# A change to a kernel

A Trainium2 kernel in Tile. Each change is traced through the code before it is run; then its result is given, and at the end why.

## The reference

~~~python
import jax, jax.numpy as jnp
from jax import lax
import numpy as np
D_MODEL = 1024
BATCH = 1
SEQ = 2048
DEPTH = 1
D_MIX = D_MODEL
D_A = D_MIX // 2
D_B = D_MIX - D_A
CHUNK = 128
H_A = 4
HD_A = D_A // H_A
H_B = 4
HD_B = D_B // H_B
CONV_W = 31
D_FF = 4 * D_MODEL
IN_COLS = 2 * D_A + 2 * D_B
EPS = 1e-6
kernel_name = "hybrid_sgu_conformer_conv_block"
def rms_norm(x, g):
    xf = x.astype(jnp.float32)
    y = xf * lax.rsqrt(jnp.mean(xf * xf, axis=-1, keepdims=True) + EPS)
    return (y * g.astype(jnp.float32)).astype(x.dtype)
def layer_norm(x, g, b):
    xf = x.astype(jnp.float32)
    mu = jnp.mean(xf, axis=-1, keepdims=True)
    var = jnp.mean(jnp.square(xf - mu), axis=-1, keepdims=True)
    y = (xf - mu) * lax.rsqrt(var + EPS)
    return (y * g.astype(jnp.float32) + b.astype(jnp.float32)).astype(x.dtype)
def spatial_gating(u_a, v_a, ln_g, ln_b, w_s, b_s):
    bsz, seq, _ = u_a.shape
    u = jax.nn.gelu(u_a, approximate=False)
    v = layer_norm(jax.nn.gelu(v_a, approximate=False), ln_g, ln_b)
    v = v.reshape(bsz, seq // CHUNK, CHUNK, H_A, HD_A)
    mask = jnp.tril(jnp.ones((CHUNK, CHUNK), dtype=w_s.dtype))
    w = w_s * mask[None]
    mixed = jnp.einsum('hts,bcshd->bcthd', w, v)
    mixed = mixed + jnp.transpose(b_s)[None, None, :, :, None]
    return u * mixed.reshape(bsz, seq, D_A)
def conformer_conv(val_b, gate_b, conv_w, conv_b, ln_g, ln_b):
    bsz, seq, _ = val_b.shape
    g = val_b * jax.nn.sigmoid(gate_b)
    c = lax.conv_general_dilated(
        g, conv_w[:, None, :].astype(g.dtype),
        window_strides=(1,), padding=[(CONV_W - 1, 0)],
        dimension_numbers=('NWC', 'WIO', 'NWC'),
        feature_group_count=D_B)
    c = c + conv_b
    c = layer_norm(c.reshape(bsz, seq, H_B, HD_B),
                   ln_g.reshape(H_B, HD_B), ln_b.reshape(H_B, HD_B))
    return jax.nn.silu(c).reshape(bsz, seq, D_B)
def setup_inputs(seed: int = 0) -> dict:
    key = jax.random.key(seed)
    ks = jax.random.split(key, 20)
    f32 = jnp.float32
    nrm = lambda k, shape, scale: jax.random.normal(k, shape, f32) * scale
    return {
        "x": jax.random.normal(ks[0], (BATCH, SEQ, D_MODEL), f32),
        "norm1_g": 1.0 + nrm(ks[1], (DEPTH, D_MODEL), 0.05),
        "w_in": nrm(ks[2], (DEPTH, D_MODEL, IN_COLS), D_MODEL ** -0.5),
        "sgu_ln_g": 1.0 + nrm(ks[3], (DEPTH, D_A), 0.05),
        "sgu_ln_b": nrm(ks[4], (DEPTH, D_A), 0.02),
        "sgu_w": nrm(ks[5], (DEPTH, H_A, CHUNK, CHUNK), CHUNK ** -0.5),
        "sgu_b": 1.0 + nrm(ks[6], (DEPTH, H_A, CHUNK), 0.1),
        "conv_w": nrm(ks[7], (DEPTH, CONV_W, D_B), CONV_W ** -0.5),
        "conv_b": nrm(ks[8], (DEPTH, D_B), 0.02),
        "conv_ln_g": 1.0 + nrm(ks[9], (DEPTH, D_B), 0.05),
        "conv_ln_b": nrm(ks[10], (DEPTH, D_B), 0.02),
        "w_out": nrm(ks[11], (DEPTH, D_MIX, D_MODEL), D_MIX ** -0.5),
        "norm2_g": 1.0 + nrm(ks[12], (DEPTH, D_MODEL), 0.05),
        "w_ff1": nrm(ks[13], (DEPTH, D_MODEL, D_FF), D_MODEL ** -0.5),
        "w_ff2": nrm(ks[14], (DEPTH, D_FF, D_MODEL), D_FF ** -0.5),
        "final_g": 1.0 + nrm(ks[15], (D_MODEL,), 0.05),
    }
def reference(x, norm1_g, w_in, sgu_ln_g, sgu_ln_b, sgu_w, sgu_b, conv_w, conv_b,
              conv_ln_g, conv_ln_b, w_out, norm2_g, w_ff1, w_ff2, final_g):
    for l in range(DEPTH):
        h = rms_norm(x, norm1_g[l])
        proj = jnp.einsum('bsd,dc->bsc', h, w_in[l])
        u_a = proj[..., :D_A]
        v_a = proj[..., D_A:2 * D_A]
        val_b = proj[..., 2 * D_A:2 * D_A + D_B]
        gate_b = proj[..., 2 * D_A + D_B:]
        a_out = spatial_gating(u_a, v_a, sgu_ln_g[l], sgu_ln_b[l], sgu_w[l], sgu_b[l])
        b_out = conformer_conv(val_b, gate_b, conv_w[l], conv_b[l],
                               conv_ln_g[l], conv_ln_b[l])
        mix = jnp.concatenate([a_out, b_out], axis=-1)
        x = x + jnp.einsum('bsc,cd->bsd', mix, w_out[l])
        h = rms_norm(x, norm2_g[l])
        f = jnp.square(jax.nn.relu(jnp.einsum('bsd,df->bsf', h, w_ff1[l])))
        x = x + jnp.einsum('bsf,fd->bsd', f, w_ff2[l])
    return rms_norm(x, final_g)
_drawn_inputs = setup_inputs
def setup_inputs(seed=0):
    import zlib
    import numpy as np
    out = dict(_drawn_inputs(seed))
    spreads = {}
    factors = {'sgu_ln_g': 4.247,
     'sgu_ln_b': 24.792,
     'conv_b': 4.045,
     'conv_ln_b': 7.055,
     'conv_ln_g': 3.636,
     'sgu_b': 2.922}
    for name, (base, spread) in spreads.items():
        noise = np.random.default_rng([zlib.crc32(name.encode()), seed]).standard_normal(out[name].shape)
        drawn = base * np.exp(spread * noise) if base else spread * noise
        out[name] = __import__('jax').numpy.asarray(drawn.astype(out[name].dtype))
    for name, factor in factors.items():
        out[name] = (out[name] * factor).astype(out[name].dtype)
    return out
~~~

## The kernel

This version passes the check below. Lines that stand in the diff are not repeated here, as marked.

~~~python
from contextlib import ExitStack
import concourse.bass as bass
import concourse.tile as tile
from concourse import mybir
from concourse.masks import make_identity
from concourse._compat import with_exitstack
F32 = mybir.dt.float32
F32R = mybir.dt.float32r
BF16 = mybir.dt.bfloat16
AF = mybir.ActivationFunctionType
ALU = mybir.AluOpType
P = 128
D = 1024
S = 2048
NB = 4
TB = 512
KD = D // P
NF = 32
TAPS = 31
HALO = TAPS - 1
EPS = 1e-6
V_G1, V_G2, V_LNG, V_LNB, V_CB, V_CG, V_CBE = 0, 8, 16, 20, 24, 28, 32
V_FG = 36
V_CW = 44
NV = V_CW + 4 * TAPS
# ... lines 26 to 38 stand in the diff
    tc: tile.TileContext,
    x: bass.AP,
    xt: bass.AP,
    w_ct: bass.AP,
    w_v: bass.AP,
    w_o: bass.AP,
    w_1: bass.AP,
    w_2: bass.AP,
    sgu_wt: bass.AP,
    sgu_b: bass.AP,
    vecs: bass.AP,
# ... lines 50 to 55 stand in the diff
    act = ctx.enter_context(tc.tile_pool(name="act", bufs=A_SLOTS))
    resid = ctx.enter_context(tc.tile_pool(name="resid", bufs=8))
    gpool = ctx.enter_context(tc.tile_pool(name="gpool", bufs=G_SLOTS))
    t2 = ctx.enter_context(tc.tile_pool(name="t2", bufs=T_SLOTS))
    small = ctx.enter_context(tc.tile_pool(name="small", bufs=4))
    ps_mm = ctx.enter_context(tc.tile_pool(name="ps_mm", bufs=4, space=bass.MemoryType.PSUM))
    ps_cv = ctx.enter_context(tc.tile_pool(name="ps_cv", bufs=2, space=bass.MemoryType.PSUM))
# ... lines 63 to 72 stand in the diff
    def split(src, hi, lo):
        nc.scalar.copy(hi, src)
        nc.gpsimd.tensor_tensor(lo, src, hi.bitcast(F32), op=ALU.subtract)
# ... lines 76 to 454 stand in the diff
    import numpy as np
    import concourse.bacc as bacc
    from concourse.bass_utils import run_bass_kernel_spmd
    def c(a):
        return np.ascontiguousarray(a)
    xs = np.asarray(x)[0]
    wi, wo = np.asarray(w_in)[0], np.asarray(w_out)[0]
    w1, w2 = np.asarray(w_ff1)[0], np.asarray(w_ff2)[0]
    def cols(a):
        return np.asarray(a)[0].reshape(-1, P).T
    cw = np.asarray(conv_w)[0].reshape(TAPS, 4, P).transpose(2, 1, 0).reshape(P, 4 * TAPS)
    arrays = {
        "x": c(xs),
        "xt": c(xs.reshape(NB, TB, 4, 2, P).transpose(0, 2, 4, 3, 1)),
        "w_ct": c(wi.reshape(KD, P, 16, P).transpose(2, 1, 0, 3)),
        "w_v": c(wi[:, 512:1024].reshape(4, 2, P, 512).transpose(0, 2, 1, 3)),
        "w_o": c(wo.reshape(KD, P, KD, P).transpose(2, 1, 0, 3)),
        "w_1": c(w1.reshape(KD, P, NF, P).transpose(2, 1, 0, 3)),
        "w_2": c(w2.reshape(NF, P, D)),
        "sgu_wt": c(np.asarray(sgu_w)[0].transpose(0, 2, 1)),
        "sgu_b": c(np.asarray(sgu_b)[0]),
        "vecs": c(np.concatenate(
# ... lines 477 to 490 stand in the diff
~~~

## The check

Each version is built for the chip and then run in the instruction-level simulator with its race detector on. The run must end, and the outputs must be finite and agree with the reference within bounds. A version can fail by a data race, a semaphore race, a deadlock, NaN or inf, wrong values, a read of memory that it has not written, or a refusal by the build. The simulator fills memory that was never written with NaN and refuses most reads of bytes that still belong to an earlier tile. Tile gives a tile its slot at its first write; tiles of one tag take their slots in the order in which the code first writes them, while other ready work may be reordered; a deadlock over slots is found when the kernel is built. The race detector takes semaphore waits and drains, with what follows from them, as order. Queue order serves between TensorE's matmuls and transposes, except in the row-tile case below; on another engine it does not order a compute instruction's write after an earlier compute instruction's read, whatever the distance. It also counts as data races, when nothing orders them, two engines on one PSUM bank and 32-partition quadrant, reads included; two matmuls from different row tiles of one tiling mode into one bank and quadrant; and two Pool instructions in which different Q7 cores both read or both write the same 16 partitions, the cores being counted from each operand's start partition. A wait on an engine's compute instruction covers its earlier compute instructions. Most reads of SBUF or PSUM bytes last written under another tensor's name are refused, padding included.

## Change 1, to the kernel above

~~~diff
--- before.py
+++ after.py
@@ -26,13 +26,23 @@
 CH = 2
 W_SLOTS = 10
 R_SLOTS = 2
-A_SLOTS = 22
-G_SLOTS = 6
-T_SLOTS = 9
-AHEAD = 5
-BG = 7
-BG_F = 3
-CONV_LAG = 2
+A_SLOTS = 20
+G_SLOTS = 17
+T_SLOTS = 8
+AHEAD = 3
+LAG = 1.5
+class Clocked:
+    def __init__(self, engine, cost):
+        self.engine, self.cost, self.time = engine, cost, 0.0
+    def __getattr__(self, name):
+        op = getattr(self.engine, name)
+        def call(out, *args, **kwargs):
+            n = 1
+            for d in out.shape[1:]:
+                n *= d
+            self.time += self.cost(n)
+            return op(out, *args, **kwargs)
+        return call
 @with_exitstack
 def hybrid_block_kernel(
     ctx: ExitStack,
@@ -50,6 +60,8 @@
     out: bass.AP,
 ):
     nc = tc.nc
+    dve = Clocked(nc.vector, lambda n: 0.12 + n / 960.0)
+    pe = Clocked(nc.tensor, lambda n: n / 2400.0)
     const = ctx.enter_context(tc.tile_pool(name="const", bufs=1))
     wpool = ctx.enter_context(tc.tile_pool(name="wpool", bufs=W_SLOTS))
     rpool = ctx.enter_context(tc.tile_pool(name="rpool", bufs=R_SLOTS))
@@ -63,10 +75,14 @@
     ps_tp = ctx.enter_context(tc.tile_pool(name="ps_tp", bufs=2, space=bass.MemoryType.PSUM))
     def tmp(name, dtype=F32):
         return t2.tile([P, 512], dtype, tag="tmp", name=name)
+    def held(name):
+        return gpool.tile([P, HALO + TB], F32, tag="g", name=name)[:, :TB]
     def mm_tile(name):
         return ps_mm.tile([P, 512], F32, tag="mm", name=name)
     def tp_tile(name):
         return ps_tp.tile([P, 512], F32, tag="tp", name=name)
+    def tiny(name, n=4):
+        return small.tile([P, n], F32, tag=f"{name}{n}", name=name)
     def act_pair(name):
         return (act.tile([P, 1024], F32R, tag="act", name=f"{name}_hi"),
                 act.tile([P, 1024], F32R, tag="act", name=f"{name}_lo"))
@@ -76,379 +92,438 @@
     def halves(pair):
         return [(pair[0][:, a * 512:a * 512 + 512], pair[1][:, a * 512:a * 512 + 512])
                 for a in range(2)]
-    def mm3(ps, terms):
-        n = len(terms)
-        for i, ((lh, ll), (rh, rl)) in enumerate(terms):
-            nc.tensor.matmul(ps, lh, rh, start=(i == 0), stop=False)
-            nc.tensor.matmul(ps, lh, rl, start=False, stop=False)
-            nc.tensor.matmul(ps, ll, rh, start=False, stop=(i == n - 1))
-    def cut(hl, sl):
+    def mm3(ps, lhs, rhs, start, stop):
+        (lh, ll), (rh, rl) = lhs, rhs
+        pe.matmul(ps, lh, rh, start=start, stop=False)
+        pe.matmul(ps, lh, rl, start=False, stop=False)
+        pe.matmul(ps, ll, rh, start=False, stop=stop)
+    def blk(hl, k):
+        sl = slice(k * P, k * P + P)
         return hl[0][:, sl], hl[1][:, sl]
-    def blk(hl, k):
-        return cut(hl, slice(k * P, k * P + P))
     def col_ap(c):
         return w_ct[c].rearrange("p k c -> p (k c)")
-    stream = []
-    order_g = [c for j in range(4) for c in (12 + j, 8 + j)]
-    def plan_g():
-        stream.extend(col_ap(c) for c in order_g)
-    def plan_v():
-        stream.extend(w_v[kp].rearrange("p a c -> p (a c)") for kp in range(4))
-        stream.extend(col_ap(j) for j in range(4))
-    def plan_o():
-        stream.extend(w_o[d].rearrange("p k c -> p (k c)") for d in range(KD))
-    def plan_f():
-        for c in range(NF // CH):
-            stream.extend(w_1[c * CH + f].rearrange("p k c -> p (k c)") for f in range(CH))
-            stream.extend(w_2[c * CH + f] for f in range(CH))
-    loaded = []
+    stage_weights = {
+        "g": [col_ap(c) for j in range(4) for c in (12 + j, 8 + j)],
+        "v": [w_v[kp].rearrange("p a c -> p (a c)") for kp in range(4)]
+        + [col_ap(j) for j in range(4)],
+        "o": [w_o[d].rearrange("p k c -> p (k c)") for d in range(KD)],
+        "f": [ap for c in range(NF // CH) for ap in
+              [w_1[c * CH + f].rearrange("p k c -> p (k c)") for f in range(CH)]
+              + [w_2[c * CH + f] for f in range(CH)]],
+    }
+    stream = [ap for stage in "vgvgvgovgofoof" for ap in stage_weights[stage]]
+    raws, loaded = [], []
     taken = [0]
+    def load_w(n):
+        while len(raws) < min(n, len(stream)):
+            raw = rpool.tile([P, 1024], F32, tag="raw", name="raw")
+            nc.sync.dma_start(raw, stream[len(raws)])
+            raws.append(raw)
     def prefetch(n):
-        while len(loaded) < min(taken[0] + n, len(stream)):
+        while len(loaded) < min(n, len(stream)):
+            load_w(len(loaded) + 1)
             hi = wpool.tile([P, 1024], F32R, tag="w", name="w_hi")
             lo = wpool.tile([P, 1024], F32R, tag="w", name="w_lo")
-            raw = rpool.tile([P, 1024], F32, tag="raw", name="raw")
-            nc.sync.dma_start(raw, stream[len(loaded)])
-            split(raw, hi, lo)
+            split(raws[len(loaded)], hi, lo)
             loaded.append((hi, lo))
+            load_w(len(loaded) + R_SLOTS - 1)
     def next_w():
-        prefetch(AHEAD)
+        prefetch(taken[0] + 1 + AHEAD)
         taken[0] += 1
         return loaded[taken[0] - 1]
+    vec = const.tile([P, NV], F32, name="vec")
+    nc.sync.dma_start(vec, vecs)
     ident = const.tile([P, P], F32, name="ident")
     make_identity(nc, ident)
     ones = const.tile([P, P], F32, name="ones")
     nc.vector.memset(ones, 1.0)
     nhalf = const.tile([P, 1], F32, name="nhalf")
     nc.vector.memset(nhalf, -0.5)
-    vec = const.tile([P, NV], F32, name="vec")
-    nc.sync.dma_start(vec, vecs)
+    wt = const.tile([P, 4, P], F32, name="wt")
+    cbias = const.tile([P, 4, P], F32, name="cbias")
     def v(off, j):
         return vec[:, off + j:off + j + 1]
-    def rsqrt(dst, src, mul, ve):
-        nc.vector.tensor_scalar(ve, src, mul, EPS, op0=ALU.mult, op1=ALU.add)
-        nc.gpsimd.tensor_tensor(dst, ve, nhalf.to_broadcast(list(dst.shape)), op=ALU.pow)
+    def rsqrt(dst, src, mul):
+        ve = tiny("ve")
+        dve.tensor_scalar(ve, src, mul, EPS, op0=ALU.mult, op1=ALU.add)
+        nc.gpsimd.tensor_tensor(dst, ve, nhalf.to_broadcast([P, 4]), op=ALU.pow)
     waiting, chains, tails = [], [], []
-    def conv_chain(j, g, done):
+    def conv_chain(j, g, dst):
         acc = ps_cv.tile([P, 512], F32, tag="cv", name="acc")
-        cw = V_CW + j * TAPS
-        nc.vector.tensor_scalar(
-            acc, g[:, 0:TB], vec[:, cw:cw + 1], v(V_CB, j), op0=ALU.mult, op1=ALU.add)
-        yield
         c = None
-        for k in range(1, TAPS):
-            if k == TAPS - 1:
-                c = tmp("c")
-            nc.vector.scalar_tensor_tensor(
-                acc if c is None else c, g[:, k:k + TB], vec[:, cw + k:cw + k + 1], acc,
-                op0=ALU.mult, op1=ALU.add)
-            yield
-        tails.append([CONV_LAG, conv_tail(j, c, done)])
-    def conv_tail(j, c, done):
+        for k in range(TAPS):
+            cw = V_CW + j * TAPS + k
+            w = vec[:, cw:cw + 1]
+            if k == 0:
+                dve.tensor_scalar(acc, g[:, 0:TB], w, v(V_CB, j), op0=ALU.mult, op1=ALU.add)
+            else:
+                if k == TAPS - 1:
+                    c = tmp("c")
+                dve.scalar_tensor_tensor(
+                    acc if c is None else c, g[:, k:k + TB], w, acc, op0=ALU.mult, op1=ALU.add)
+            yield
+        tails.append([dve.time + LAG, conv_tail(j, c, dst)])
+    def conv_tail(j, c, dst):
         pt = tp_tile("ct")
         st = small.tile([P, 4, 6], F32, tag="st", name="st")
         mv = small.tile([P, 4, 2], F32, tag="mv", name="mv")
-        rs = small.tile([P, 4], F32, tag="rs", name="rs")
-        ve = small.tile([P, 4], F32, tag="ve", name="ve")
-        ch = tmp("ch")
-        for i in range(4):
-            nc.tensor.transpose(pt[:, i * P:(i + 1) * P], c[:, i * P:(i + 1) * P], ident)
-        for i in range(4):
-            nc.vector.bn_stats(st[:, i, :], pt[:, i * P:(i + 1) * P])
-            nc.vector.bn_aggr(mv[:, i, :], st[:, i, :])
-        rsqrt(rs, mv[:, :, 1], 1.0, ve)
-        for i in range(4):
-            nc.vector.tensor_scalar(
-                ch[:, i * P:(i + 1) * P], pt[:, i * P:(i + 1) * P], mv[:, i, 0:1], rs[:, i:i + 1],
-                op0=ALU.subtract, op1=ALU.mult)
-        yield
+        rs = tiny("rs")
+        for i in range(4):
+            pe.transpose(pt[:, i * P:(i + 1) * P], c[:, i * P:(i + 1) * P], ident)
+        for i in range(4):
+            dve.bn_stats(st[:, i, :], pt[:, i * P:(i + 1) * P])
+        for i in range(4):
+            dve.bn_aggr(mv[:, i, :], st[:, i, :])
+        rsqrt(rs, mv[:, :, 1], 1.0)
+        yield dve.time + 2 * LAG
+        for i in range(4):
+            dve.tensor_scalar(
+                c[:, i * P:(i + 1) * P], pt[:, i * P:(i + 1) * P], mv[:, i, 0:1],
+                rs[:, i:i + 1], op0=ALU.subtract, op1=ALU.mult)
+        yield dve.time + LAG
         pb = tp_tile("cb")
         for i in range(4):
-            nc.tensor.transpose(pb[:, i * P:(i + 1) * P], ch[:, i * P:(i + 1) * P], ident)
-        y = gpool.tile([P, HALO + TB], F32, tag="g", name="y")
-        nc.scalar.activation(y[:, :TB], pb, AF.Silu, scale=v(V_CG, j), bias=v(V_CBE, j))
-        done(j, y[:, :TB])
-    def step(n):
+            pe.transpose(pb[:, i * P:(i + 1) * P], c[:, i * P:(i + 1) * P], ident)
+        y = held("y")
+        nc.scalar.activation(y, pb, AF.Silu, scale=v(V_CG, j), bias=v(V_CBE, j))
+        dst[4 + j] = y
+        yield None
+    def background():
         for t in list(tails):
-            t[0] -= 1
-            if t[0] <= 0:
-                if next(t[1], 0) == 0:
+            if pe.time >= t[0]:
+                t[0] = next(t[1])
+                if t[0] is None:
                     tails.remove(t)
-        for _ in range(n):
+        while dve.time < pe.time:
             while len(chains) < 2 and waiting:
                 chains.append(waiting.pop(0))
             if not chains:
+                dve.time = pe.time
                 return
             ch = chains.pop(0)
             if next(ch, 0) != 0:
                 chains.append(ch)
-    def flush():
-        while waiting or chains or tails:
-            step(BG)
-    def norm1_stats(b):
-        ss = small.tile([P, 4], F32, tag="ss", name="ss1")
-        ve = small.tile([P, 4], F32, tag="ve", name="ve")
-        r1 = small.tile([P, 4], F32, tag="r1", name="r1")
-        for i in range(4):
-            xin = rpool.tile([P, 1024], F32, tag="raw", name="xin")
-            nc.sync.dma_start(xin, x[(4 * b + i) * P:(4 * b + i + 1) * P, :])
+    queue = []
+    def tick(n=2):
+        background()
+        while n and queue:
+            if next(queue[0], 0) == 0:
+                queue.pop(0)
+            else:
+                n -= 1
+    def drain():
+        while queue:
+            if next(queue[0], 0) == 0:
+                queue.pop(0)
+    def norm1(b, r):
+        ss = tiny("ss")
+        xin = []
+        def load(i):
+            xin.append(act.tile([P, 1024], F32, tag="act", name="xin"))
+            nc.sync.dma_start(xin[i], x[(4 * b + i) * P:(4 * b + i + 1) * P, :])
+        load(0)
+        for i in range(4):
+            if i < 3:
+                load(i + 1)
+            yield
             junk = t2.tile([P, 1024], BF16, tag="tmp", name="junk")
-            nc.scalar.activation(junk, xin, AF.Square, accum_out=ss[:, i:i + 1])
-        rsqrt(r1, ss, 1.0 / D, ve)
-        return r1
-    def spread(r):
+            nc.scalar.activation(junk, xin[i], AF.Square, accum_out=ss[:, i:i + 1])
+        rsqrt(r, ss, 1.0 / D)
+    def spread(r, ps):
+        dg = tmp("dg")
+        for i in range(4):
+            dve.tensor_scalar_mul(dg[:, i * P:(i + 1) * P], ident, r[:, i:i + 1])
+        yield
+        pe.matmul(ps, ones, dg, start=True, stop=True)
+    def make_h(b, h):
+        r = tiny("r1")
+        yield from norm1(b, r)
+        yield
         ps = tp_tile("rbc")
-        dg = tmp("dg")
-        for i in range(4):
-            nc.vector.tensor_scalar_mul(dg[:, i * P:(i + 1) * P], ident, r[:, i:i + 1])
-        nc.tensor.matmul(ps, ones, dg, start=True, stop=True)
-        return ps
-    def make_h(b):
-        ps = spread(norm1_stats(b))
-        h = []
+        yield from spread(r, ps)
+        hf = []
+        def load(k):
+            hf.append(tmp("hf"))
+            nc.sync.dma_start(hf[k], xt[b, k // 2, :, k % 2, :])
+        load(0)
+        for k in range(KD):
+            if k < KD - 1:
+                load(k + 1)
+            yield
+            if k % 2 == 0:
+                pair = halves(act_pair("h"))
+            dve.scalar_tensor_tensor(
+                hf[k], hf[k], v(V_G1, k), ps, op0=ALU.mult, op1=ALU.mult)
+            split(hf[k], *pair[k % 2])
+            h.append(pair[k % 2])
+    def split_mix(src, mix):
+        pair = None
+        for k in range(KD):
+            if k % 2 == 0:
+                pair = halves(act_pair("m"))
+            split(src[k], *pair[k % 2])
+            mix.append(pair[k % 2])
+            yield
+    def load_resid(b, xr):
         for kp in range(4):
-            for a, hl in enumerate(halves(act_pair("h"))):
-                hf = tmp("hf")
-                nc.sync.dma_start(hf, xt[b, kp, :, a, :])
-                nc.vector.scalar_tensor_tensor(
-                    hf, hf, v(V_G1, 2 * kp + a), ps, op0=ALU.mult, op1=ALU.mult)
-                split(hf, *hl)
-                h.append(hl)
-        return h
-    def proj_cols(h, name):
+            t = resid.tile([P, 1024], F32, tag="xr", name="xr")
+            tc.keep_in_program_order(
+                nc.sync.dma_start(t, xt[b, kp].rearrange("p a t -> p (a t)")))
+            xr += [t[:, 0:512], t[:, 512:1024]]
+            yield
+    def square_add(acc, src):
+        sq = tmp("sq")
+        nc.scalar.activation(sq, src, AF.Square)
+        if not acc:
+            acc.append(sq)
+        else:
+            nc.gpsimd.tensor_tensor(acc[0], acc[0], sq, op=ALU.add)
+    def rms(acc, ps):
+        yield
+        pc = tp_tile("ssum")
+        for i in range(4):
+            pe.matmul(pc[:, i:i + 1], acc[0][:, i * P:(i + 1) * P], ones[:, 0:1],
+                      start=True, stop=True)
+        r = tiny("r1")
+        rsqrt(r, pc[:, 0:4], 1.0 / D)
+        yield
+        yield from spread(r, ps)
+    def make_h2(xr, acc, ht):
+        ps = tp_tile("rbc2")
+        yield from rms(acc, ps)
+        for k in range(KD):
+            yield
+            if k % 2 == 0:
+                pair = halves(act_pair("h2"))
+            hf = tmp("hf")
+            dve.scalar_tensor_tensor(hf, xr[k], v(V_G2, k), ps, op0=ALU.mult, op1=ALU.mult)
+            split(hf, *pair[k % 2])
+            ht.append(pair[k % 2])
+    def finish(b, xr, acc):
+        ps = tp_tile("rbc3")
+        yield from rms(acc, ps)
+        for kp in range(4):
+            yield
+            o = act.tile([P, 1024], F32, tag="act", name="o")
+            for a in range(2):
+                dve.scalar_tensor_tensor(
+                    o[:, a * 512:a * 512 + 512], xr[2 * kp + a], v(V_FG, 2 * kp + a), ps,
+                    op0=ALU.mult, op1=ALU.mult)
+            nc.sync.dma_start(out[b, kp].rearrange("p a t -> p (a t)"), o)
+    def columns(h, name):
         w = next_w()
         ps = mm_tile(name)
-        mm3(ps, [(blk(w, k), h[k]) for k in range(KD)])
+        for k in range(KD):
+            mm3(ps, blk(w, k), h[k], k == 0, k == KD - 1)
         return ps
-    prev = [None] * 4
-    def stage_g(b, h, done):
+    halo = [None] * 4
+    def stage_g(b, h, dst, late, r_rows=None):
         for j in range(4):
-            pg = proj_cols(h, "pg")
+            pg = columns(h, "pg")
             sg = tmp("sg")
-            nc.scalar.activation(sg, pg, AF.Sigmoid)
-            step(BG)
-            pv = proj_cols(h, "pv")
+            if r_rows is None:
+                nc.scalar.activation(sg, pg, AF.Sigmoid)
+            else:
+                dve.tensor_tensor(sg, pg, r_rows, op=ALU.mult)
+                nc.scalar.activation(sg, sg, AF.Sigmoid)
+                nc.gpsimd.tensor_tensor(sg, sg, r_rows, op=ALU.mult)
+            if late:
+                late.pop()()
+            tick()
+            pv = columns(h, "pv")
             g = gpool.tile([P, HALO + TB], F32, tag="g", name="g")
             if b == 0:
                 nc.gpsimd.memset(g[:, :HALO], 0.0)
             else:
-                nc.gpsimd.tensor_copy(g[:, :HALO], prev[j])
-            nc.vector.tensor_tensor(g[:, HALO:], pv, sg, op=ALU.mult)
+                nc.gpsimd.tensor_copy(g[:, :HALO], halo[j])
+            dve.tensor_tensor(g[:, HALO:], pv, sg, op=ALU.mult)
             if b < NB - 1:
-                prev[j] = small.tile([P, HALO], F32, tag="halo", name="halo", bufs=8)
-                nc.gpsimd.tensor_copy(prev[j], g[:, TB:])
-            waiting.append(conv_chain(j, g, done))
-            step(BG)
-    written = set()
-    def new_mix():
-        return [None] * KD
-    def mix_part(mix, first):
-        for kp in range(2):
-            mix[first + 2 * kp:first + 2 * kp + 2] = halves(act_pair("m"))
-    def stage_v(b, h, mix):
+                halo[j] = small.tile([P, HALO], F32, tag="halo", name="halo", bufs=5)
+                nc.gpsimd.tensor_copy(halo[j], g[:, TB:])
+            waiting.append(conv_chain(j, g, dst))
+            tick()
+    def stage_v(b, h, dst, r=None):
         ps = [mm_tile("pvv") for _ in range(4)]
         for kp in range(4):
             w = halves(next_w())
             for i in range(4):
                 for a in range(2):
                     k = 2 * kp + a
-                    (lh, ll), (rh, rl) = cut(h[k], slice(i * P, i * P + P)), w[a]
-                    nc.tensor.matmul(ps[i], lh, rh, start=(k == 0), stop=False)
-                    nc.tensor.matmul(ps[i], lh, rl, start=False, stop=False)
-                    nc.tensor.matmul(ps[i], ll, rh, start=False, stop=(k == KD - 1))
-            step(BG)
-        vh = []
-        for i in range(4):
-            gv = tmp("gv")
-            nc.scalar.activation(gv, ps[i], AF.Gelu)
+                    mm3(ps[i], blk(h[k], i), w[a], k == 0, k == KD - 1)
+            tick()
+        mv = small.tile([P, 4, 2], F32, tag="mv", name="vmv")
+        rs = tiny("rs")
+        gv = []
+        for i in range(4):
+            gv.append(tmp("gv"))
+            nc.scalar.activation(
+                gv[i], ps[i], AF.Gelu, scale=1.0 if r is None else r[:, i:i + 1])
             st = small.tile([P, 6], F32, tag="vst", name="vst")
-            mv = small.tile([P, 2], F32, tag="vmv", name="vmv")
-            rs = small.tile([P, 1], F32, tag="vrs", name="vrs")
-            ve = small.tile([P, 1], F32, tag="vve", name="vve")
-            nc.vector.bn_stats(st, gv)
-            nc.vector.bn_aggr(mv, st)
-            rsqrt(rs, mv[:, 1:2], 1.0, ve)
-            vn = tmp("vn")
-            nc.vector.tensor_scalar(
-                vn, gv, mv[:, 0:1], rs, op0=ALU.subtract, op1=ALU.mult)
-            vh.append(vn)
-        mix_part(mix, 0)
-        late = []
+            dve.bn_stats(st, gv[i])
+            dve.bn_aggr(mv[:, i, :], st)
+        rsqrt(rs, mv[:, :, 1], 1.0)
+        r_rows = None
+        if r is not None:
+            pr = tp_tile("rbc")
+            for _ in spread(r, pr):
+                pass
+            r_rows = held("r_rows")
+            dve.tensor_copy(r_rows, pr)
         def gate(j, u):
             pm = tp_tile("sgu")
             for i in range(4):
-                nc.tensor.matmul(
-                    pm[:, i * P:(i + 1) * P], vh[i][:, j * P:(j + 1) * P], wt[:, j, :],
+                pe.matmul(
+                    pm[:, i * P:(i + 1) * P], gv[i][:, j * P:(j + 1) * P], wt[:, j, :],
                     start=True, stop=True)
             pm3 = pm.rearrange("p (c t) -> p c t", t=P)
-            nc.vector.scalar_tensor_tensor(
+            dve.scalar_tensor_tensor(
                 pm3, pm3, v(V_LNG, j), cbias[:, j:j + 1, :].to_broadcast([P, 4, P]),
                 op0=ALU.mult, op1=ALU.add)
-            nc.vector.tensor_tensor(u, pm, u, op=ALU.mult)
-            split(u, *mix[j])
+            dve.tensor_tensor(u, pm, u, op=ALU.mult)
+            dst[j] = u
+        late = []
         for j in range(4):
-            pu = proj_cols(h, "pu")
-            u = tmp("u")
-            nc.scalar.activation(u, pu, AF.Gelu)
-            if late:
+            pu = columns(h, "pu")
+            u = held("u")
+            if r_rows is not None:
+                dve.tensor_tensor(u, pu, r_rows, op=ALU.mult)
+            nc.scalar.activation(u, pu if r_rows is None else u, AF.Gelu)
+            if j == 0:
+                for i in range(4):
+                    dve.tensor_scalar(
+                        gv[i], gv[i], mv[:, i, 0:1], rs[:, i:i + 1],
+                        op0=ALU.subtract, op1=ALU.mult)
+            else:
                 gate(*late.pop())
             late.append((j, u))
-            step(BG)
-        return lambda: gate(*late.pop())
-    def put_mix(mix):
-        def done(j, y):
-            written.add((id(mix), 4 + j))
-            split(y, *mix[4 + j])
-        return done
-    def rms_begin():
-        return {"acc": None, "sq": None}
-    def rms_add(state, src):
-        sq = tmp("sq")
-        nc.scalar.activation(sq, src, AF.Square)
-        if state["acc"] is None:
-            state["acc"] = sq
-        else:
-            nc.gpsimd.tensor_tensor(state["acc"], state["acc"], sq, op=ALU.add)
-    def rms_end(state):
-        ps = tp_tile("ssum")
-        for i in range(4):
-            nc.tensor.matmul(ps[:, i:i + 1], state["acc"][:, i * P:(i + 1) * P], ones[:, 0:1],
-                             start=True, stop=True)
-        ve = small.tile([P, 4], F32, tag="ve", name="ve")
-        r = small.tile([P, 4], F32, tag="r1", name="r")
-        rsqrt(r, ps[:, 0:4], 1.0 / D, ve)
-        return spread(r)
-    def load_resid(b):
-        xr = []
-        for kp in range(4):
-            t = resid.tile([P, 1024], F32, tag="xr", name="xr")
-            nc.sync.dma_start(t, xt[b, kp].rearrange("p a t -> p (a t)"))
-            xr += [t[:, 0:512], t[:, 512:1024]]
-        return xr
-    def stage_o(b, mix, xr):
-        while any((id(mix), 4 + j) not in written for j in range(4)):
-            step(BG)
-        sums = rms_begin()
+            tick()
+        return [lambda: gate(*late.pop())], r_rows
+    def stage_o(mix, xr, acc, n=2):
         for d in range(KD):
-            w = next_w()
-            ps = mm_tile("po")
-            mm3(ps, [(blk(w, k), mix[k]) for k in range(KD)])
-            nc.vector.tensor_tensor(xr[d], ps, xr[d], op=ALU.add)
-            rms_add(sums, xr[d])
-            step(BG)
-        return sums
-    def stage_h(xr, sums):
-        rb = rms_end(sums)
-        ht = []
-        for kp in range(4):
-            for a, hl in enumerate(halves(act_pair("h2"))):
-                k = 2 * kp + a
-                hf = tmp("hf")
-                nc.vector.scalar_tensor_tensor(
-                    hf, xr[k], v(V_G2, k), rb, op0=ALU.mult, op1=ALU.mult)
-                split(hf, *hl)
-                ht.append(hl)
-        return ht
-    def stage_f(half, xrs, hts):
+            ps = columns(mix, "po")
+            dve.tensor_tensor(xr[d], ps, xr[d], op=ALU.add)
+            square_add(acc, xr[d])
+            tick(n)
+    def stage_f(half, xrs, hts, before_last):
         nchunk = NF // CH
-        sums = [rms_begin(), rms_begin()]
+        accs = [[], []]
+        def up(w1, t):
+            fk = []
+            for f in range(CH):
+                if f % 2 == 0:
+                    pair = halves(act_pair("f"))
+                ps = mm_tile("pf")
+                for k in range(KD):
+                    mm3(ps, blk(w1[f], k), hts[t][k], k == 0, k == KD - 1)
+                r = tmp("r")
+                nc.scalar.activation(r, ps, AF.Relu)
+                dve.scalar_tensor_tensor(r, ps, 0.0, r, op0=ALU.max, op1=ALU.mult)
+                split(r, *pair[f % 2])
+                fk.append(pair[f % 2])
+                tick()
+            return fk
+        def down(w2, t, fk, last):
+            for d in range(KD):
+                ps = mm_tile("py")
+                for f in range(CH):
+                    mm3(ps, blk(w2[f], d), fk[f], f == 0, f == CH - 1)
+                dve.tensor_tensor(xrs[t][d], ps, xrs[t][d], op=ALU.add)
+                if last:
+                    square_add(accs[t], xrs[t][d])
+                if d % 4 == 3:
+                    tick(6 if last else 2)
         for c in range(nchunk):
+            last = c == nchunk - 1
             w1 = [next_w() for _ in range(CH)]
-            ft = []
+            if c == 0:
+                f0 = up(w1, 0)
+                w2 = [next_w() for _ in range(CH)]
+                down(w2, 0, f0, last)
+                drain()
+                down(w2, 1, up(w1, 1), last)
+                continue
+            fks = [up(w1, t) for t in range(2)]
+            w2 = [next_w() for _ in range(CH)]
+            if last:
+                before_last()
             for t in range(2):
-                fk = []
-                pairs = [hl for _ in range(CH // 2) for hl in halves(act_pair("f"))]
-                for f in range(CH):
-                    ps = mm_tile("pf")
-                    mm3(ps, [(blk(w1[f], k), hts[t][k]) for k in range(KD)])
-                    r = tmp("r")
-                    nc.scalar.activation(r, ps, AF.Relu)
-                    hl = pairs[f]
-                    nc.vector.scalar_tensor_tensor(r, ps, 0.0, r, op0=ALU.max, op1=ALU.mult)
-                    split(r, *hl)
-                    fk.append(hl)
-                    step(BG_F)
-                ft.append(fk)
-            w2 = [next_w() for _ in range(CH)]
-            for t in range(2):
-                for d in range(KD):
-                    ps = mm_tile("py")
-                    mm3(ps, [(blk(w2[f], d), ft[t][f]) for f in range(CH)])
-                    nc.vector.tensor_tensor(xrs[t][d], ps, xrs[t][d], op=ALU.add)
-                    if c == nchunk - 1:
-                        rms_add(sums[t], xrs[t][d])
-                    if d % 4 == 3:
-                        step(BG_F)
-                if c == nchunk - 1:
-                    finish(2 * half + t, xrs[t], sums[t])
-    def finish(b, xr, sums):
-        rb = rms_end(sums)
-        for k in range(KD):
-            nc.vector.scalar_tensor_tensor(
-                xr[k], xr[k], v(V_FG, k), rb, op0=ALU.mult, op1=ALU.mult)
-            nc.sync.dma_start(out[k * P:(k + 1) * P, b * TB:(b + 1) * TB], xr[k])
-    plan_g(); plan_v(); plan_g(); plan_o(); plan_v(); plan_g(); plan_o(); plan_f()
-    plan_v(); plan_g(); plan_o(); plan_v(); plan_o(); plan_f()
-    hs = {0: make_h(0)}
-    prefetch(3)
-    wt = const.tile([P, 4, P], F32, name="wt")
+                down(w2, t, fks[t], last)
+                if last:
+                    queue.append(finish(2 * half + t, xrs[t], accs[t]))
+    h = [[] for _ in range(NB)]
+    h2 = [[] for _ in range(NB)]
+    parts = [[None] * KD for _ in range(NB)]
+    mix = [[] for _ in range(NB)]
+    xr = [[] for _ in range(NB)]
+    acc = [[] for _ in range(NB)]
+    xk = []
+    for kp in range(4):
+        load_w(min(kp + 1, R_SLOTS))
+        xk.append(act.tile([P, 1024], F32, tag="act", name="xk"))
+        nc.sync.dma_start(xk[kp], xt[0, kp].rearrange("p a t -> p (a t)"))
+    r0 = tiny("r1")
+    stats = norm1(0, r0)
+    next(stats)
     nc.sync.dma_start(wt, sgu_wt.rearrange("h s t -> s h t"))
+    nc.sync.dma_start(cbias, sgu_b.unsqueeze(0).to_broadcast([P, 4, P]))
     nc.gpsimd.affine_select(
         out=wt, in_=wt, pattern=[[0, 4], [1, P]], compare_op=ALU.is_ge, fill=0.0,
         base=0, channel_multiplier=-1)
-    cbias = const.tile([P, 4, P], F32, name="cbias")
-    nc.sync.dma_start(cbias, sgu_b.unsqueeze(0).to_broadcast([P, 4, P]))
+    for kp in range(4):
+        prefetch(kp + 1)
+        for a, hl in enumerate(halves(act_pair("h"))):
+            xa = xk[kp][:, a * 512:a * 512 + 512]
+            g1 = v(V_G1, 2 * kp + a)
+            nc.scalar.activation(hl[0], xa, AF.Copy, scale=g1)
+            dve.scalar_tensor_tensor(
+                hl[1], xa, g1, hl[0].bitcast(F32), op0=ALU.mult, op1=ALU.subtract)
+            h[0].append(hl)
+    queue.append(stats)
+    late, r_rows = stage_v(0, h[0], parts[0], r0)
     for j in range(4):
         ps = tp_tile("rowsum")
-        nc.tensor.matmul(ps[:, :P], ones, wt[:, j, :], start=True, stop=True)
-        nc.vector.scalar_tensor_tensor(
+        pe.matmul(ps[:, :P], ones, wt[:, j, :], start=True, stop=True)
+        dve.scalar_tensor_tensor(
             cbias[:, j, :], ps[:, :P], v(V_LNB, j), cbias[:, j, :], op0=ALU.mult, op1=ALU.add)
-    mix = [new_mix() for _ in range(NB)]
-    xr = [None] * NB
-    sums = [None] * NB
-    kept = {}
-    def with_part(b):
-        def done(j, y):
-            if mix[b][4] is None:
-                mix_part(mix[b], 4)
-            put_mix(mix[b])(j, y)
-        return done
-    def keep(j, y):
-        kept[j] = y
-    stage_g(0, hs[0], with_part(0))
-    hs[1] = make_h(1)
-    fin = stage_v(0, hs[0], mix[0])
-    stage_g(1, hs[1], with_part(1))
-    fin()
-    xr[0] = load_resid(0)
-    sums[0] = stage_o(0, mix[0], xr[0])
-    hs[2] = make_h(2)
-    fin = stage_v(1, hs[1], mix[1])
-    stage_g(2, hs[2], keep)
-    fin()
-    h2a = stage_h(xr[0], sums[0])
-    xr[1] = load_resid(1)
-    sums[1] = stage_o(1, mix[1], xr[1])
-    h2b = stage_h(xr[1], sums[1])
-    stage_f(0, xr[0:2], [h2a, h2b])
-    hs[2] = make_h(2)
-    fin = stage_v(2, hs[2], mix[2])
-    hs[3] = make_h(3)
-    stage_g(3, hs[3], with_part(3))
-    fin()
-    mix_part(mix[2], 4)
-    for j in range(4):
-        put_mix(mix[2])(j, kept[j])
-    xr[2] = load_resid(2)
-    sums[2] = stage_o(2, mix[2], xr[2])
-    fin = stage_v(3, hs[3], mix[3])
-    h2a = stage_h(xr[2], sums[2])
-    fin()
-    flush()
-    xr[3] = load_resid(3)
-    sums[3] = stage_o(3, mix[3], xr[3])
-    h2b = stage_h(xr[3], sums[3])
-    stage_f(1, xr[2:4], [h2a, h2b])
+    queue.append(make_h(1, h[1]))
+    stage_g(0, h[0], parts[0], late, r_rows)
+    drain()
+    late, _ = stage_v(1, h[1], parts[1])
+    queue.append(make_h(2, h[2]))
+    stage_g(1, h[1], parts[1], late)
+    drain()
+    late, _ = stage_v(2, h[2], parts[2])
+    queue.append(split_mix(parts[0], mix[0]))
+    queue.append(load_resid(0, xr[0]))
+    stage_g(2, h[2], parts[2], late)
+    drain()
+    queue.append(make_h(3, h[3]))
+    stage_o(mix[0], xr[0], acc[0])
+    drain()
+    queue.append(make_h2(xr[0], acc[0], h2[0]))
+    late, _ = stage_v(3, h[3], parts[3])
+    queue.append(split_mix(parts[1], mix[1]))
+    queue.append(load_resid(1, xr[1]))
+    stage_g(3, h[3], parts[3], late)
+    drain()
+    stage_o(mix[1], xr[1], acc[1])
+    queue.append(make_h2(xr[1], acc[1], h2[1]))
+    def to_second_half():
+        queue.append(split_mix(parts[2], mix[2]))
+    stage_f(0, xr[0:2], h2[0:2], to_second_half)
+    drain()
+    queue.append(load_resid(2, xr[2]))
+    drain()
+    queue.append(load_resid(3, xr[3]))
+    queue.append(split_mix(parts[3], mix[3]))
+    stage_o(mix[2], xr[2], acc[2])
+    drain()
+    queue.append(make_h2(xr[2], acc[2], h2[2]))
+    stage_o(mix[3], xr[3], acc[3])
+    drain()
+    queue.append(make_h2(xr[3], acc[3], h2[3]))
+    stage_f(1, xr[2:4], h2[2:4], lambda: None)
+    drain()
 _INS = ["x", "xt", "w_ct", "w_v", "w_o", "w_1", "w_2", "sgu_wt", "sgu_b", "vecs"]
 def kernel(x, norm1_g, w_in, sgu_ln_g, sgu_ln_b, sgu_w, sgu_b, conv_w, conv_b,
            conv_ln_g, conv_ln_b, w_out, norm2_g, w_ff1, w_ff2, final_g):
@@ -477,14 +552,16 @@
             [cols(a) for a in (norm1_g, norm2_g, sgu_ln_g, sgu_ln_b, conv_b, conv_ln_g, conv_ln_b)]
             + [np.asarray(final_g).reshape(-1, P).T, cw], axis=1)),
     }
-    nc = bacc.Bacc("TRN2", target_bir_lowering=False, num_devices=1)
+    nc = bacc.Bacc("TRN2", target_bir_lowering=False, num_devices=1,
+                   dynamic_dma_scratch_size=1024)
     args, ins = [], {}
     for name in _INS:
         a = arrays[name]
         ins[f"in_{name}"] = a
         args.append(nc.dram_tensor(f"in_{name}", a.shape, mybir.dt.from_np(a.dtype), kind="ExternalInput").ap())
-    o = nc.dram_tensor("out_0", (D, S), F32, kind="ExternalOutput").ap()
-    with tile.TileContext(nc) as tc:
+    o = nc.dram_tensor("out_0", (NB, 4, P, 2, TB), F32, kind="ExternalOutput").ap()
+    with tile.TileContext(nc, schedule_with_timeline_sim=True) as tc:
         hybrid_block_kernel(tc, *args, o)
     r = run_bass_kernel_spmd(nc, [ins], core_ids=[0])
-    return c(r.results[0]["out_0"].T).reshape(1, S, D)
+    y = r.results[0]["out_0"].transpose(0, 4, 1, 3, 2)
+    return c(y).reshape(1, S, D)
~~~

### Trace

1. The diff, in its order.
 - Constants: `A_SLOTS = 20`, `G_SLOTS = 17`, `T_SLOTS = 8`, `AHEAD = 3`. `Clocked` wraps engines to count time in Python.
 - Helpers: `held` (tag "g"), `tiny` (tags "ve4", "rs4", "ss4", "r14"), `mm3` per k.
 - Weights: `stream` from a stage string; `load_w`/`prefetch` over raw (2 slots) and w (10 slots).
 - Const: `vec`, `wt`, `cbias` allocated early; `rsqrt` takes its own "ve".
 - Conv: chains are paced by `dve.time`, tails have three steps and store `dst[4 + j]`.
 - Work queue: `norm1`, `make_h`, `split_mix`, `load_resid`, `make_h2`, `finish`.
 - Stages: block 0 uses unnormalised h with `r` and `r_rows`.
 - Main: new order, rowsum loop after `stage_v(0, ...)`.
 - Host: DMA scratch 1024, output (NB, 4, P, 2, TB), timeline scheduling.

2. Space per partition.
 - w 10*4096 = 40960, raw 8192, act 20*4096 = 81920, resid 32768.
 - g 17*2176 (2168 padded to 32) = 36992, tmp 8*2048 = 16384. Sum 217216.
 - Const: 512+512+32+672+2048+2048 = 5824. Sum 223040.
 - Small: four tiny tags 512, st 384, mv 128, vst 128, halo 5*128 = 640, together 1792. Total 224832.
 - The Trainium skill gives 224 KiB = 229376 active; less 1024 of scratch leaves 228352. It fits by about 3,400 bytes if the parameter sizes the carveout. No DMA is issued from GpSimd in the printed lines. PSUM uses 4+2+2 = 8 banks.

3. Weight stream. The string "vgvgvgovgofoof" matches the calls v0 g0 v1 g1 v2 g2 o0 v3 g3 o1 f o2 o3 f. `next_w` at index t loads through t+3. In `stage_f` chunk 0, w2's `next_w` writes pair 5 into pair 0's slot before `up(w1, 1)` is coded. Does it lock? Those matmuls need only pairs 0 and 1, already loaded, and the blocked split is other work that can be passed. No cycle.

4. r0. `next(stats)` loads xin 0 and 1. Tick 1 in `stage_v` advances i=1 and i=2; tick 2 advances i=3 and then runs `rsqrt(r, ss, 1.0 / D)`. The Gelu with `scale=r[:, i:i + 1]` comes after four ticks, so r0 is written. Token i*128+p sits on partition p, column i, in both. The value is right.

5. Block 0 algebra. `pg * r_rows`, sigmoid, then `* r_rows` folds r into the gate, so `pv * sg` equals val*sigmoid(gate). `u` is Gelu(pu*r). The split `hl[1] = xa*g1 - hl[0]` is SBUF on VectorE, legal. GpSimd's new multiply `sg * r_rows` reads SBUF only.

6. Act slots. Start: 4 xk + 2 xin + 8 h = 14, then xin 2 and 3 make 16. `make_h(1)`: 8 + 4 + 8 = 20. Around stage_g(3): h[3] 8 + h2[0] 8 + mix1 8 = 24. Mix1's last four tiles wait for h[3], released by the last pv matmuls. Does that pv need a g tile, which itself waits on mix1? It writes PSUM; four mm slots can hold the blocked pv results, so the matmuls end, h[3] frees, the splits run. `stage_f`: 16 + 4 = 20.

7. G slots. At stage_v(2), blocks 0 and 1 hold 8 each = 16, u2_0 is the 17th. u2_1 waits for `split_mix(parts[0])`, coded later, which needs only act slots, with 12 free. No cycle. The same form at stage_v(3) needs u1_0 to u1_2 released: mix1's first four tiles bring act to exactly 20, so it passes.

8. Is `src[k]` ever None in `split_mix`? A conv chain costs 31*0.653 = 20.3 in `dve.time`, four with tails about 90. A v or g stage is about 41 of `pe.time`. Block 0 chains begin near 51 and end near 175; parts[0][4] is wanted after 205. Block 1 ends near 285, wanted near 343. Block 2 ends shortly before `stage_f(0)`, block 3 inside it. The margin is wide.

9. Residuals: xr[0] and xr[1] fill 8 slots; xr[2] is loaded after `drain()` has run both `finish` generators. `xr` lists are full before each `stage_o`. The lines of `tc.keep_in_program_order` are unseen; every earlier raw DMA in code depends only on earlier weights, so no loop shows.

10. `cbias`: who completes it, and before which read? First write: `nc.sync.dma_start(cbias, sgu_b...)`. Second: `cbias[:, j, :], ps[:, :P], v(V_LNB, j), cbias[:, j, :]`, which adds ln_b times the masked row sum. Reads: `gate`, through `cbias[:, j:j + 1, :].to_broadcast([P, 4, P])`.
 - In `stage_v(0, h[0], parts[0], r0)`, j=0 does `late.append((0, u))`; j=1 takes the else branch, `gate(*late.pop())`, so gate 0; j=2 does gate 1; j=3 does gate 2. Only gate 3 is returned as a lambda.
 - The main code runs `late, r_rows = stage_v(0, ...)` first, and only then the loop over `tp_tile("rowsum")`. In program order, gates 0, 1 and 2 of block 0 read `cbias` holding sgu_b alone. Tile keeps the later update behind those reads (write after read), so this is not a race but a fixed old value.
 - The previous code updated cbias before its first `stage_v`. Gate 3 runs in stage_g(0) through `late.pop()()`, after the loop, and blocks 1 to 3 read the completed bias.

11. Could the missing term be small or supplied elsewhere? `gate` adds ln_g times the mixed value plus cbias; gv is only `(gv - mean)*rs`, so ln_b enters nowhere else. The reference has ln_b * sum_s w[t,s]. ln_b has spread 0.02*24.792 = 0.5, and the row sum spread is sqrt((t+1)/128), up to 1. The error is about 0.35 rms in the mixed value, multiplied by u, for channels 0..383 of tokens 0..511. It passes through w_out into x and both later norms. The kernel otherwise keeps hi/lo products near fp32, so this stands far above rounding. It is finite.

12. Remaining: output tile layout (b, kp, p, a, t) transposed (0,4,1,3,2) gives token then channel (2kp+a)*128+p, right. `wt` is loaded and masked before `gate`. Halo needs 5 buffers: each old one is copied just before its replacement, right.

13. Weighing: the slot cycles and the space total close, the latter by about 3,400 bytes. The stale `cbias` in three gates of block 0 is certain on every schedule, since program order itself fixes it. The forecast is wrong finite values in the first 512 tokens.

Verdict before the run: it gives wrong values (chance of passing: 4 in 100).

### Result

The version gave wrong values.

~~~text
output 0 (1, 2048, 1024): relative error 2.191e-02 (under 2e-2 is asked for); farthest at (0, 374, 677): -0.5381898283958435 for -1.0713943243026733
~~~

## Trying a fix

Step 10 found this. The relative error 2.191e-02, against the asked 2e-2, with its farthest point (0, 374, 677) at token 374 of block 0, fits `gate` 0 to 2 reading `cbias` too early. The repair must place the rowsum loop before `stage_v(0, ...)`.

~~~diff
--- before.py
+++ after.py
@@ -480,5 +480,4 @@
             h[0].append(hl)
     queue.append(stats)
-    late, r_rows = stage_v(0, h[0], parts[0], r0)
     for j in range(4):
         ps = tp_tile("rowsum")
@@ -486,4 +485,5 @@
         dve.scalar_tensor_tensor(
             cbias[:, j, :], ps[:, :P], v(V_LNB, j), cbias[:, j, :], op0=ALU.mult, op1=ALU.add)
+    late, r_rows = stage_v(0, h[0], parts[0], r0)
     queue.append(make_h(1, h[1]))
     stage_g(0, h[0], parts[0], late, r_rows)
~~~

All four `cbias` updates now precede every `gate` in program order, so block 0 gets the same completed bias as the other blocks. The rowsum tiles take the two tp slots before any other tp tile and need only `wt`, `ones`, `vec` and `cbias`, so no slot cycle arises, and no space is added. The ticks before the Gelu with `r0` stay four. What remains is a second, smaller value error under the first, which seems unlikely. Chance of passing: 91 in 100.

The patched version passed the check.

The pass confirms that the place of the `rowsum` loop was the fault, and shows no second one over the bounds; the patched version was not run on a chip. The patch cures it. "The repair must place the rowsum loop before `stage_v(0, ...)`" is too strong: it need only come before `gate` 0, so a place inside `stage_v` ahead of j = 1 would serve, if the loop ran there for block 0 alone: it adds to `cbias` in place, so each further run would add the term again.

## Why change 1 failed

The rule comes from Tile's dependency tracking: a read written in the code ahead of a write gets the value from before that write, on every schedule. A deferred call counts where it runs, not where it is returned. The kernel before the change was protected because its `rowsum` loop stood ahead of the first stage call. A chip would compute the same wrong values.

The trace in hindsight. The forecast was right, and by the true cause. Step 10 decided it by unrolling `late` and placing three gates ahead of the update; step 11 showed that no other line supplies the term. Step 12 overstates one thing: the halo tag has 5 buffers but does not need them, since each old tile is copied before its replacement is first written, so 4 would serve.

The space limit in step 2 rested on a guess about the scratch parameter, and step 9 left `tc.keep_in_program_order` unseen. That the run reached a numeric comparison settles that the build accepted the space and slots and that no deadlock came first. The error was only just above 2e-2, so the size of the miss was less safe than its existence.

To carry over. When set-up work on a constant tile is moved past a stage call, unroll the deferred calls inside that stage and check which of them read the tile before its last update in program order.
